# A change to a kernel

A Trainium2 kernel in raw Bass for eight cores. Each change is traced through the code before it is run; then its result is given, and at the end why.

## The inputs

From the reference program:

~~~python
D_MODEL = 1024
BATCH = 4
SEQ = 8192
DEPTH = 1
CHUNK = 64
MIX_WIDTH = D_MODEL
CONV_WIDTH = D_MODEL // 2
CONV_HEADS = 8
CONV_K = 31
GMLP_WIDTH = D_MODEL // 2
GMLP_HEADS = 8
GMLP_HEAD_DIM = GMLP_WIDTH // GMLP_HEADS
GMLP_CHUNK = 2 * CHUNK
IN_WIDTH = 2 * CONV_WIDTH + 2 * GMLP_WIDTH
D_FF = 2816
FFN_CONV_K = 3
NORM_EPS = 1e-6
LN_EPS = 1e-5
kernel_name = "hybrid_conformer_gmlp_convffn_block"
def setup_inputs(seed: int = 0) -> dict:
    key = jax.random.key(seed)
    ks = jax.random.split(key, 24)
    f32 = jnp.float32
    nrm = lambda k, s, scale: jax.random.normal(k, s, f32) * scale
    L = DEPTH
    return {
        "x": jax.random.normal(ks[0], (BATCH, SEQ, D_MODEL), f32),
        "mix_norm_g": 1.0 + nrm(ks[1], (L, D_MODEL), 0.02),
        "w_in": nrm(ks[2], (L, D_MODEL, IN_WIDTH), D_MODEL ** -0.5),
        "b_in": nrm(ks[3], (L, IN_WIDTH), 0.02),
        "conv_a_w": nrm(ks[4], (L, CONV_K, CONV_WIDTH), CONV_K ** -0.5),
        "conv_a_b": nrm(ks[5], (L, CONV_WIDTH), 0.02),
        "ln_a_g": 1.0 + nrm(ks[6], (L, CONV_WIDTH), 0.02),
        "ln_a_b": nrm(ks[7], (L, CONV_WIDTH), 0.02),
        "ln_b_g": 1.0 + nrm(ks[8], (L, GMLP_WIDTH), 0.02),
        "ln_b_b": nrm(ks[9], (L, GMLP_WIDTH), 0.02),
        "w_spatial": nrm(ks[10], (L, GMLP_HEADS, GMLP_CHUNK, GMLP_CHUNK), GMLP_CHUNK ** -0.5),
        "b_spatial": 1.0 + nrm(ks[11], (L, GMLP_HEADS, GMLP_CHUNK), 0.02),
        "w_out": nrm(ks[12], (L, MIX_WIDTH, D_MODEL), MIX_WIDTH ** -0.5),
        "ffn_norm_g": 1.0 + nrm(ks[13], (L, D_MODEL), 0.02),
        "w_up": nrm(ks[14], (L, D_MODEL, 2 * D_FF), D_MODEL ** -0.5),
        "conv_f_w": nrm(ks[15], (L, FFN_CONV_K, 2 * D_FF), FFN_CONV_K ** -0.5),
        "conv_f_b": nrm(ks[16], (L, 2 * D_FF), 0.02),
        "w_down": nrm(ks[17], (L, D_FF, D_MODEL), D_FF ** -0.5),
        "final_norm_g": 1.0 + nrm(ks[18], (D_MODEL,), 0.02),
    }
~~~

## The kernel

This version passes the check below. Parts that the changes do not touch are left out, as marked.

~~~python
import numpy as np
from contextlib import ExitStack
import concourse.bass as bass
import concourse.mybir as mybir
from concourse.bass_utils import run_bass_kernel_spmd
F32 = mybir.dt.float32
BF16 = mybir.dt.bfloat16
AF = mybir.ActivationFunctionType
ALU = mybir.AluOpType
NCORES = 8
D = 1024
SEQ = 8192
TOK = 4096
HALO = 128
TT = 512
# ... lines 16 to 18 left out
KD = D // 128
RMS_EPS = 1e-6
LN_EPS = 1e-5
NSLOT = 4
NSET = 3
NX = 3
SLOT_EL = 4608
CONV_K = 31
NPH = 4
NSH = 9
MB = TT // NPH
# ... lines 30 to 37 left out
C_CFB = C_CFW + 132
C_HM = C_CFB + 44
C_EPSR = C_HM + 1
C_EPSL = C_EPSR + 1
NV = C_EPSL + 1
U_OUT, U_UP, U_DN, U_CV, NUNIT = 4, 6, 17, 25, 29
def unit_el(u):
    return 4096 if u < U_DN else 11 * 256 if u < U_CV else 4 * NSH * 128
def unit_of(item):
    s = item[0]
    if s in ("G", "V"):
        return item[2] // 2
    if s == "B":
        return 2
    if s == "U":
        return 3
    if s == "O":
        return U_OUT + item[2] // 4
    if s == "up":
        return U_UP + item[2] // 2
    if s == "dn":
        return U_DN + 2 * item[2] + item[3]
    if s == "C":
        return U_CV + item[2]
    return None
# ... lines 63 to 100 stand in the diff
    for f in range(1, nt + 1):
        m, t = f + 1, f + 2
        mix = m <= nt
        p += [("cor", f)] if f > 1 else []
        for j in range(NFC):
# ... lines 106 to 108 left out
            if f > 1:
# ... lines 110 to 115 left out
                elif j == 7 and t <= nt:
                    p += [("x", t)]
            if mix:
                p += {
                    0: [("G", m, 0), ("G", m, 1), ("sig", m, 0), ("sig", m, 1)],
                    1: [("V", m, 0), ("glu", m, 0)],
# ... lines 122 to 151 stand in the diff
                p += [("O", m, k), ("xa", m, k)]
                p += [("y1", t, (k,))] if t <= nt else []
            p += [("sq2", m)]
        p += [("dn", f, 2, 0)]
        if mix:
            p += [("st2", m), ("r2", m), ("y2", m)]
        p += [("dn", f, 2, 1), ("xd", f, 2), ("sq3", f, range(6)), ("dn", f, 3, 0), ("dn", f, 3, 1), ("xd", f, 3)]
    p += [("sq3", nt, (6, 7)), ("st3", nt), ("r3", nt)] + [("fin", nt, k) for k in range(KD)]
    return p
def unit_uses(plan):
    uses = []
    for it in plan:
        u = unit_of(it)
        if u is not None and (u, max(it[1], 1)) not in uses:
# ... lines 166 to 169 left out
    for it in plan:
        if it[0] == "up" and n == 8:
            i, n = 0, 4
        if it[0] in ("st1", "st2", "st3", "rs", "G", "V", "B", "U", "S", "C", "O", "ME", "bh"):
# ... lines 174 to 181 left out
def n_cv(m, c):
    return (2 * c + m if m < 2 else 4 * m + c) + 1
def n_o(m, k):
    return (8 * (k // 4) + 4 * m + k % 4 if m < 2 else 8 * m + k) + 1
def n_pair(f, j):
    return (f - 1) * NFC + j
# ... lines 188 to 194 stand in the diff
    vecs_d = dt("vecs", [128, NV], F32, kind="ExternalInput").ap()
    bv_d = dt("bv", [128, 512], F32, kind="ExternalInput").ap()
    wsT_d = dt("wsT", [128, 8, 128], F32, kind="ExternalInput").ap()
    mask_d = dt("maskT", [128, 128], F32, kind="ExternalInput").ap()
# ... lines 199 to 217 stand in the diff
        ring = [sb(f"ring{i}", [128, SLOT_EL], BF16) for i in range(NSLOT)]
        xbuf = [sb(f"xb{i}", [128, KD, TT], F32) for i in range(NX)]
        y = sb("y", [128, KD, TT], BF16)
# ... lines 221 to 227 stand in the diff
        vt = sb("vt", [128, 4, 512], F32)
        vb = sb("vb", [128, 4, 512], BF16)
        st_r = sb("st_r", [128, TT], F32)
        st_mu = sb("st_mu", [128, TT], F32)
        st_t = sb("st_t", [128, TT], F32)
        st_ra = sb("st_ra", [128, TT], F32)
        g = sb("g", [128, NFC, TT], BF16)
        acc = [sb(f"acc{i}", [128, 2, TT], F32) for i in range(NSET)]
# ... lines 236 to 240 left out
        bsb = sb("bsb", [128, 4, 128], F32)
        bv = sb("bv_s", [128, 512], F32)
        vecs = sb("vecs_s", [128, NV], F32)
        onesm = sb("onesm", [128, 128], BF16)
        ones5 = sb("ones5", [128, 128], BF16)
        half = sb("half", [128, 4], F32)
        bst = sb("bst", [128, 4, 6], F32)
# ... lines 248 to 254 stand in the diff
        cvh, cuh = (t[:].rearrange("x q c -> x c q") for t in (cvh_t, cuh_t))
        ych = sb("ych", [128, KD, 4], BF16)
        mxh = sb("mxh", [128, KD, 4], BF16)
        bagh = sb("bagh", [128, 1, 2], F32)
        rsbh = sb("rsbh", [128, 1], F32)
        ps = es.enter_context(nc.psum_tensor("ps", [128, 8, 512], F32))
        y1h = g[:, 0:2, :].rearrange("p a (b t) -> p (a b) t", t=128)
        vbh = g[:, 2:3, :]
        caw = acc[0][:].rearrange("p a t -> p (a t)")[:, 0:16 * NSH * NPH].rearrange("p (g d q) -> p g d q", g=16, d=NSH)
        wsT = acc[1][:].rearrange("p a (b t) -> p (a b) t", t=128)
        maskT = acc[2][:, 0, 0:128]
        same = acc[2][:, 0, 128:160]
        vth = acc[2][:, 1:2, :]
# ... lines 268 to 278 stand in the diff
        pe_up, pe_bh, pe_dh, pe_dn = sem("pe_up"), sem("pe_bh"), sem("pe_dh"), sem("pe_dn")
        a_q1, a_q2, a_q3 = sem("a_q1"), sem("a_q2"), sem("a_q3")
        a_r1, a_r2, a_r3 = sem("a_r1"), sem("a_r2"), sem("a_r3")
        a_th, a_gu, a_gv, a_yc, a_ra, a_mx = (sem("a_th"), sem("a_gu"), sem("a_gv"), sem("a_yc"), sem("a_ra"),
                                              sem("a_mx"))
        a_uv, a_uh, a_si, a_own = sem("a_uv"), sem("a_uh"), sem("a_si"), sem("a_own")
        d_on, d_bsb, d_y1, d_yh, d_y2, d_fin = (sem("d_on"), sem("d_bsb"), sem("d_y1"), sem("d_yh"), sem("d_y2"),
                                                sem("d_fin"))
        d_a, d_vt, d_bag, d_vl, d_mb = sem("d_a"), sem("d_vt"), sem("d_bag"), sem("d_vl"), sem("d_mb")
        d_cw, d_cc, d_hc, d_var, d_ln, d_xa = (sem("d_cw"), sem("d_cc"), sem("d_hc"), sem("d_var"), sem("d_ln"),
                                               sem("d_xa"))
        d_cg, d_cv, d_xd, d_own = sem("d_cg"), sem("d_cv"), sem("d_xd"), sem("d_own")
        p_ms, p_rs, p_add, p_g = sem("p_ms"), sem("p_rs"), sem("p_add"), sem("p_g")
        block = es.enter_context(nc.Block())
        vcol = lambda c: vecs[:, c:c + 1]
        slotv = lambda sl: ring[sl][:, 0:4096].rearrange("p (k e) -> p k e", k=KD)
        width1 = lambda m: HALO if m == 0 else TT
        acols = lambda m: slice(HALO - 32, HALO) if m == 0 else slice(0, TT)
        ocols = lambda m: slice(HALO - 4, HALO) if m == 0 else slice(0, TT)
# ... lines 298 to 304 stand in the diff
        cv_of = lambda m: cvh if m == 0 else vt
        cu_of = lambda m: cuh if m == 0 else cu
        yc_of = lambda m: ych if m == 0 else y1
        mx_of = lambda m: mxh if m == 0 else mx
        x_of = lambda m: xbuf[m % NX]
        ffn_bank = lambda n: 2 * (n % 2)
        ffn_no = lambda f, i: 26 * (f - 1) + i
        def unit_done(u, m):
            if u < 2:
                return pe_v, n_a(m, 2 * u + 1)
            if u == 2:
                return pe_b, n_v(m, 3)
            if u == 3:
                return pe_u, 4 * m + 4
            if u < U_UP:
                return pe_o, n_o(m, 4 * (u - U_OUT) + 3)
            if u < U_DN:
                j = 2 * (u - U_UP) + 1
                return (pe_bh, j + 1) if m == 1 else (pe_up, 2 * n_pair(m, j) + 2)
            if u < U_CV:
                s, h = divmod(u - U_DN, 2)
                return (pe_dh, 4 * (m - 1) + s + 1) if h == 0 else (pe_dn, 8 * (m - 1) + 2 * s + 2)
            return pe_c, n_cv(m, u - U_CV)
        def pe(e):
            started = set()
            held = {}
            def weights(it):
                key = (unit_of(it), max(it[1], 1))
# ... lines 333 to 342 stand in the diff
            def bank(b, sem_read, value):
                if b in held:
                    e.wait_ge(*held[b])
                held[b] = (sem_read, value)
                return ps[:, b, :]
            for it in plan:
                s, m = it[0], it[1]
                b0 = bank_no.get(it + (0,))
                if s in ("st1", "st2", "st3"):
                    ready, rd, done, n, W, src = {
# ... lines 353 to 361 left out
                    i.then_inc(done, 1)
# ... lines 363 to 370 left out
                elif s in ("G", "V", "U"):
# ... lines 372 to 374 left out
                    cols = ocols(m) if s == "U" else acols(m)
                    W = cols.stop - cols.start
                    rd, done = {"G": (a_th, pe_g), "V": (d_a, pe_v), "U": (a_gu, pe_u)}[s]
# ... lines 378 to 383 left out
                    i.then_inc(done, 1)
# ... lines 385 to 392 left out
                elif s == "S":
                    c = it[2]
                    e.wait_ge(d_vl, m + 1)
                    o = bank(b0, d_mb, 4 * m + c + 1)
                    t0 = 124 if m == 0 else 0
                    for b in range(1 if m == 0 else 4):
                        for hh in range(2):
                            h = 2 * c + hh
                            i = e.matmul(o[64 * hh:64 * hh + 64, b * 128:(b + 1) * 128 - t0],
                                         vb_of(m)[:, b, 64 * h:64 * h + 64], wsm[:, h, t0:], start=True, stop=True)
                    i.then_inc(pe_s, 1)
                elif s == "C":
# ... lines 405 to 411 stand in the diff
                            w = ring[sl][:, (q * NSH + d) * 128:(q * NSH + d + 1) * 128]
                            if m == 0:
                                out, col = o[:, q:q + 1], aph[:, 4 * ch + q, d - 1:d]
                            else:
                                out, col = o[:, q * MB:(q + 1) * MB], aph[:, 4 * ch + q, d:d + MB]
# ... lines 417 to 423 stand in the diff
                            i = e.matmul(o[:, 0:no(m)], ones5[:], yc_of(m)[:, 4 * part + c, 0:no(m)],
                                         start=c == 0, stop=c == 3)
                    i.then_inc(pe_me, 1)
                elif s == "O":
                    k = it[2]
                    sv = slotv(weights(it))
                    if k == 0:
                        e.wait_ge(d_mb, 4 * m + 4)
# ... lines 432 to 479 left out
        def act(e):
            own = [0]
            def rsqrt(out, in_, eps, ready):
                own[0] += 1
                e.activation(out=out, in_=in_, func=AF.Ln, bias=vcol(eps), scale=1.0).then_inc(a_own, 1)
# ... lines 485 to 490 left out
            for it in plan:
                s, m = it[0], it[1]
                if s == "sq1":
# ... lines 494 to 497 left out
                    for k in range(KD):
                        if k % 4 == 0:
                            e.wait_ge(xl[m % NX][k // 4], 16 * (m // NX + 1))
                        i = e.activation(out=sq[:, k, 0:width1(m)], in_=x_of(m)[:, k, 0:width1(m)], func=AF.Square)
                    i.then_inc(a_q1, 1)
                elif s == "r1":
                    if m == 0:
                        e.wait_ge(cst, 16)
# ... lines 506 to 509 left out
                    else:
                        e.wait_ge(d_fin, 8 * (m - 3))
                    e.wait_ge(pe_r1, m + 1)
                    rsqrt(st_r[:, 0:width1(m)], ps[:, bank_no[("st1", m, 0)], 0:width1(m)], C_EPSR, a_r1)
                elif s == "sig":
# ... lines 515 to 518 left out
                    e.activation(out=th[c % 2][:, 0:na(m)], in_=ps[:, bank_no[("G", m, c, 0)], 0:na(m)],
                                 func=AF.Sigmoid, bias=vcol(C_BIN + 4 + c), scale=1.0).then_inc(a_th, 1)
                elif s == "gel":
# ... lines 522 to 525 left out
                    for c in it[3]:
                        e.wait_ge(pe_u, 4 * m + c + 1)
                        if m > 1 and c == 0:
                            e.wait_ge(a_mx, 4 * m)
                        e.activation(out=gu_of(m)[:, c, :], in_=ps[:, bank_no[("U", m, c, 0)], 0:no(m)],
                                     func=AF.Gelu, bias=vcol(C_BIN + 8 + c), scale=1.0).then_inc(a_gu, 1)
# ... lines 532 to 540 stand in the diff
                    for c in range(4) if m == 0 else (2 * h, 2 * h + 1):
                        src = cu_of(m)[:, c, :]
                        e.activation(out=yc_of(m)[:, c, :], in_=src, func=AF.Identity, bias=vcol(C_CB + c), scale=1.0)
                        i = e.activation(out=yc_of(m)[:, 4 + c, :], in_=src, func=AF.Square, bias=vcol(C_CB + c),
                                         scale=1.0)
                    i.then_inc(a_yc, 2 if m == 0 else 1)
# ... lines 547 to 549 left out
                elif s == "sil":
                    for c in range(4):
                        e.wait_ge(d_ln, 4 * m + c + 1)
# ... lines 553 to 560 stand in the diff
                    if m == 0:
                        e.wait_ge(pe_r1, min(nt, 2) + 1)
                    elif m == 1 or m == nt:
# ... lines 564 to 566 left out
                    for k in range(KD):
                        e.wait_ge(d_xa, n_o(m, k))
                        i = e.activation(out=sq[:, k, 0:no(m)], in_=x_of(m)[:, k, ocols(m)], func=AF.Square)
                    i.then_inc(a_q2, 1)
                elif s == "r2":
                    if m == 0:
                        e.wait_ge(d_y1, 8 * min(nt, 2) + 8)
# ... lines 574 to 577 left out
                    elif m > 2:
                        e.wait_ge(d_fin, 8 * (m - 2))
# ... lines 580 to 583 left out
                elif s == "up":
# ... lines 585 to 593 left out
                    e.activation(out=bbuf[q % 2][:], in_=ps[:, bb, :], func=AF.Identity, bias=0.0,
                                 scale=vcol(C_CFW + 44 + j)).then_inc(a_uv, 1)
                    e.wait_ge(pe_up, 2 * q + 2)
                    e.activation(out=acg[:, 1, :], in_=ps[:, bb + 1, :], func=AF.Identity,
                                 bias=vcol(C_CFB + NFC + j), scale=vcol(C_CFW + 88 + NFC + j)).then_inc(a_uv, 1)
# ... lines 599 to 615 left out
                elif s == "r3":
                    if m < nt:
                        e.wait_ge(d_y2, 8 * (m + 1))
                    elif nt > 1:
                        e.wait_ge(d_fin, 8 * (nt - 1))
                    e.wait_ge(pe_r3, m)
                    rsqrt(st_r[:], ps[:, bank_no[("st3", m, 0)], :], C_EPSR, a_r3)
        def dve(e):
# ... lines 624 to 643 left out
            for it in plan:
                s, m = it[0], it[1]
                if s == "y1":
# ... lines 647 to 649 left out
                    for k in it[2]:
                        e.scalar_tensor_tensor(out=y1_of(m)[:, k, :], in0=x_of(m)[:, k, 0:width1(m)],
                                               scalar=vcol(C_G1 + k), in1=st_r[:, 0:width1(m)],
                                               op0=ALU.mult, op1=ALU.mult).then_inc(d_y1, 1)
                elif s == "rs":
# ... lines 655 to 661 left out
                    mine(e.tensor_scalar(out=st_mu[:, 0:128], in0=ps[:, bank_no[("rs", c, 0)], 0:128], scalar1=512.0,
                                         scalar2=vcol(C_LBB + c), op0=ALU.mult, op1=ALU.mult))
                    own_done()
                    e.tensor_tensor(out=bsb[:, c, :], in0=bsb[:, c, :], in1=st_mu[:, 0:128],
                                    op=ALU.add).then_inc(d_bsb, 1)
                    e.wait_ge(d_bsb, c + 1)
                elif s == "glu":
                    c = it[2]
# ... lines 670 to 693 stand in the diff
                                    op=ALU.add).then_inc(d_vt, 1)
                elif s == "bn":
                    b = it[2]
# ... lines 697 to 701 left out
                elif s == "vln":
                    e.wait_ge(p_rs, m + 1)
                    bg, rs = (bagh, rsbh) if m == 0 else (bag, rsb)
# ... lines 705 to 710 left out
                elif s == "mb":
# ... lines 712 to 719 left out
                    else:
                        blk = lambda t: t.rearrange("p (b t) -> p b t", t=128)
                        mine(e.scalar_tensor_tensor(out=blk(tmp), in0=blk(pp), scalar=vcol(C_LBG + c),
                                                    in1=bsb[:, c:c + 1, :].to_broadcast([128, 4, 128]),
                                                    op0=ALU.mult, op1=ALU.add))
                    own_done()
                    e.tensor_tensor(out=mx_of(m)[:, 4 + c, :], in0=tmp, in1=gu_of(m)[:, c, :],
                                    op=ALU.mult).then_inc(d_mb, 1)
                elif s == "cw":
                    ch = it[1]
                    n = use_no[(U_CV + ch, 1)]
# ... lines 731 to 737 stand in the diff
                            out=w, in0=caw[:, 4 * ch + q, :, :].unsqueeze(3).to_broadcast([128, NSH, NPH, 32]),
                            in1=same.unsqueeze(1).unsqueeze(1).to_broadcast([128, NSH, NPH, 32]), op=ALU.mult)
                    i.then_inc(d_cw, 1)
                elif s == "cev":
                    ch = it[2]
                    e.wait_ge(pe_c, n_cv(m, ch))
                    if ch == 0:
                        e.wait_ge(d_vl, m + 1)
# ... lines 746 to 753 stand in the diff
                    mine(e.tensor_copy(out=st_mu[:, 0:W], in_=ps[:, bank_no[("ME", m, 0)], 0:W]))
                    own_done()
                    mine(e.tensor_tensor(out=st_t[:, 0:W], in0=st_mu[:, 0:W], in1=st_mu[:, 0:W], op=ALU.mult))
                    own_done()
                    e.tensor_tensor(out=st_t[:, 0:W], in0=ps[:, bank_no[("ME", m, 1)], 0:W], in1=st_t[:, 0:W],
                                    op=ALU.subtract).then_inc(d_var, 1)
# ... lines 760 to 769 stand in the diff
                    e.wait_ge(a_ra, m + 1)
                    for c in range(4):
                        e.wait_ge(d_own, own[0] - 3 + c)
                        e.tensor_tensor(out=cu_of(m)[:, c, :], in0=cu_of(m)[:, c, :], in1=st_ra[:, 0:W],
                                        op=ALU.mult).then_inc(d_ln, 1)
# ... lines 775 to 780 left out
                elif s == "y2":
                    e.wait_ge(a_r2, m + 1)
                    if m == 0:
# ... lines 784 to 788 left out
                        e.tensor_scalar(out=yh[:], in0=yh[:], scalar1=vcol(C_HM), scalar2=None,
                                        op0=ALU.mult).then_inc(d_yh, 1)
                    else:
                        for k in range(KD):
                            e.scalar_tensor_tensor(out=y[:, k, :], in0=x_of(m)[:, k, :], scalar=vcol(C_G2 + k),
                                                   in1=st_r[:], op0=ALU.mult, op1=ALU.mult).then_inc(d_y2, 1)
# ... lines 795 to 797 left out
                elif s == "up":
# ... lines 799 to 818 left out
                    e.scalar_tensor_tensor(out=acg[:, 1, 1:TT], in0=ps[:, bb + 1, 0:TT - 1], scalar=tap(1, 1),
                                           in1=acg[:, 1, 1:TT], op0=ALU.mult, op1=ALU.add).then_inc(d_cv, 1)
# ... lines 821 to 828 left out
                elif s == "fin":
                    k = it[2]
                    e.wait_ge(a_r3, m)
                    xk = x_of(m)[:, k, :]
                    e.scalar_tensor_tensor(out=xk, in0=xk, scalar=vcol(C_G3 + k), in1=st_r[:],
                                           op0=ALU.mult, op1=ALU.mult).then_inc(d_fin, 1)
        def pool(e):
            def gate(q, j):
                acg = acc[q % NSET]
# ... lines 838 to 851 stand in the diff
                    e.wait_ge(d_bag, n_v(m, nb - 1))
                    if m == 0:
                        e.wait_ge(p_ms, 1)
                    var = bg[:, :, 1]
                    e.tensor_scalar(out=var, in0=var, scalar1=LN_EPS, scalar2=1.0, op0=ALU.add,
                                    op1=ALU.mult).then_inc(p_ms, 1)
                    e.wait_ge(p_ms, m + 2)
                    e.tensor_tensor(out=rs[:], in0=var, in1=half[:, 0:nb], op=ALU.pow).then_inc(p_rs, 1)
                elif s == "up":
# ... lines 861 to 864 left out
                    e.tensor_tensor(out=ag[:, 1:TT], in0=ag[:, 1:TT], in1=bbuf[q % 2][:, 0:TT - 1],
                                    op=ALU.add).then_inc(p_add, 1)
                    if j > 0:
                        gate(q - 1, j - 1)
# ... lines 869 to 956 stand in the diff
        block.gpsimd(pool)
        block.sync(sp)
    return nc
def _host_inputs(x, mix_norm_g, w_in, b_in, conv_a_w, conv_a_b, ln_a_g, ln_a_b, ln_b_g, ln_b_b,
                 w_spatial, b_spatial, w_out, ffn_norm_g, w_up, conv_f_w, conv_f_b, w_down, final_norm_g):
    f = lambda v: np.asarray(v, dtype=np.float32)
    x = f(x)
    col = lambda v, n: f(v).reshape(n, 128).T
    vecs = np.zeros((128, NV), np.float32)
# ... lines 966 to 981 left out
    caw = np.zeros((NPH, 32, 16, NSH, NPH), np.float32)
# ... lines 983 to 989 left out
    def unit(mat, starts):
        cols = np.concatenate([np.arange(s, s + 128) for s in starts])
# ... lines 992 to 997 left out
    common = {
        "wio": wio, "wup": wup, "wdn": wdn,
        "bv": np.ascontiguousarray(np.broadcast_to(f(b_in[0])[None, 1536:2048], (128, 512))),
        "wsT": np.ascontiguousarray(f(w_spatial[0]).transpose(2, 0, 1)),
        "maskT": np.triu(np.ones((128, 128), np.float32)),
        "bs": np.ascontiguousarray(np.repeat(f(b_spatial[0]), 64, axis=0).reshape(4, 128, 128).transpose(1, 0, 2)),
        "caw": np.ascontiguousarray(caw.reshape(128, 16, NSH, NPH)),
        "same": np.tile(np.eye(32, dtype=np.float32), (NPH, 1)),
    }
    in_maps = []
# ... lines 1008 to 1021 stand in the diff
def kernel(**inputs):
    in_maps = _host_inputs(**inputs)
    nc = build_nc()
    res = run_bass_kernel_spmd(nc, in_maps, core_ids=list(range(NCORES)))
# ... lines 1026 to 1030 stand in the diff
~~~

## The check

Each version is built for the chip and then run in the instruction-level simulator with its race detector on. The run must end, and the outputs must be finite and agree with the reference within bounds. A version can fail by a data race, a semaphore race, a deadlock, NaN or inf, wrong values, a read of memory that it has not written, or a refusal by the build. The simulator fills memory that was never written with NaN and refuses most reads of bytes that still belong to an earlier tile.

## Change 1, to the kernel above

~~~diff
--- before.py
+++ after.py
@@ -63,38 +63,38 @@
 def make_plan(nt):
     p = []
     both = (0, 1)
-    p += [("sq1", 0), ("st1", 0), ("r1", 0), ("y1", 0, range(8)), ("sq1", 1), ("st1", 1), ("r1", 1), ("y1", 1, range(8))]
+    p += [("sq1", 0), ("st1", 0), ("r1", 0), ("y1", 0, range(8))]
+    p += [("rs", c) for c in range(4)]
+    p += [("sq1", 1), ("st1", 1), ("r1", 1), ("y1", 1, range(8))]
     for c in (0, 2):
         for m in both:
             p += [("G", m, c), ("G", m, c + 1), ("sig", m, c), ("sig", m, c + 1)]
             p += [("V", m, c), ("V", m, c + 1), ("glu", m, c), ("glu", m, c + 1)]
-        p += [("keep", c // 2)]
-    p += [("rs", c) for c in range(4)]
-    p += [("ain", 0), ("ain", 1)]
+    p += [("ainw", 1), ("cw", 0), ("cw", 1)]
     p += [("B", 0, 0), ("vb", 0, 0), ("B", 1, 0), ("vb", 1, 0), ("B", 1, 1), ("vb", 1, 1), ("B", 1, 2), ("vb", 1, 2),
-          ("B", 1, 3), ("vb", 1, 3), ("keep", 2)]
-    p += [("U", 0, c) for c in range(4)] + [("U", 1, c) for c in range(4)] + [("keep", 3)]
+          ("B", 1, 3), ("vb", 1, 3)]
+    p += [("ainr", 1)]
+    p += [("U", 0, c) for c in range(4)] + [("U", 1, c) for c in range(4)]
     p += [("gel", 0, (0,), range(4)), ("gel", 1, range(4), range(4))]
-    p += [("cw", 0), ("cw", 1)]
-    p += [("bn", 0, 0), ("rstd", 0), ("bn", 1, 0), ("bn", 1, 1), ("bn", 1, 2), ("bn", 1, 3), ("rstd", 1)]
-    p += [("vln", 0), ("vln", 1), ("cw", 2), ("cw", 3)]
+    p += [("cw", 2), ("bn", 0, 0), ("rstd", 0), ("bn", 1, 0), ("bn", 1, 1), ("bn", 1, 2), ("bn", 1, 3), ("rstd", 1)]
+    p += [("cw", 3), ("vln", 0), ("vln", 1)]
     p += [("C", 0, 0), ("C", 1, 0), ("cev", 0, 0), ("cev", 1, 0), ("C", 0, 1), ("C", 1, 1), ("cev", 0, 1), ("cev", 1, 1)]
+    p += [("bkw", 1, 0)]
+    p += [("C", 0, 2), ("C", 1, 2), ("cev", 0, 2), ("cev", 1, 2), ("C", 0, 3), ("C", 1, 3), ("cev", 0, 3), ("cev", 1, 3)]
     p += [("S", m, c) for m in both for c in range(4)] + [("mb", m, c) for m in both for c in range(4)]
-    p += [("back", 1, 0)]
-    p += [("C", 0, 2), ("C", 1, 2), ("cev", 0, 2), ("cev", 1, 2), ("C", 0, 3), ("C", 1, 3), ("cev", 0, 3), ("cev", 1, 3)]
-    p += [("back", 0, 0), ("back", 1, 1)]
+    p += [("bkw", 1, 1), ("bkr", 1, 0), ("bkw", 0, 0), ("bkr", 1, 1), ("bkr", 0, 0)]
     if nt >= 2:
-        p += [("x", 2), ("sq1", 2)]
-    p += [("ylc", 0, 0), ("ME", 0), ("ylc", 1, 0), ("ylc", 1, 1), ("ME", 1)]
-    if nt >= 2:
-        p += [("st1", 2), ("r1", 2)]
+        p += [("x", 2)]
+    p += [("ylc", 1, 0), ("ylc", 1, 1), ("ylc", 0, 0), ("ME", 0), ("ME", 1)]
     p += [("lna", 0), ("ra", 0), ("lnb", 0), ("sil", 0), ("lna", 1), ("ra", 1), ("lnb", 1), ("sil", 1)]
     if nt >= 2:
-        p += [("y1", 2, range(8)), ("hcp", 2)]
+        p += [("sq1", 2)]
     for u in (0, 4):
         for m in both:
             for k in range(u, u + 4):
                 p += [("O", m, k), ("xa", m, k)]
+    if nt >= 2:
+        p += [("st1", 2), ("r1", 2), ("y1", 2, range(8)), ("hcp", 2)]
     p += [("sq2", 0), ("st2", 0), ("r2", 0), ("y2", 0), ("sq2", 1), ("st2", 1), ("r2", 1), ("y2", 1)]
     if nt >= 3:
         p += [("x", 3)]
@@ -122,30 +122,30 @@
                     2: [("V", m, 1), ("glu", m, 1)],
                     3: [("G", m, 2), ("G", m, 3), ("sig", m, 2), ("sig", m, 3)],
                     4: [("V", m, 2), ("glu", m, 2)],
-                    5: [("V", m, 3), ("glu", m, 3), ("ain", m)],
-                    6: [("B", m, 0), ("vb", m, 0)],
+                    5: [("V", m, 3), ("glu", m, 3)],
+                    6: [("B", m, 0), ("vb", m, 0), ("ainw", m)],
                     7: [("B", m, 1), ("vb", m, 1)],
-                    8: [("U", m, 0), ("U", m, 1), ("gel", m, (0, 1), (0, 1))],
+                    8: [("ainr", m), ("U", m, 0), ("U", m, 1), ("gel", m, (0, 1), (0, 1))],
                     9: [("B", m, 2), ("vb", m, 2), ("bn", m, 0), ("bn", m, 1)],
                     10: [("B", m, 3), ("vb", m, 3)],
                     11: [("U", m, 2), ("U", m, 3), ("gel", m, (2, 3), (2, 3))],
-                    12: [("bn", m, 2), ("bn", m, 3), ("rstd", m)],
-                    13: [("vln", m), ("C", m, 0), ("cev", m, 0)],
+                    12: [("bn", m, 2), ("bn", m, 3), ("rstd", m), ("C", m, 0)],
+                    13: [("vln", m), ("cev", m, 0), ("C", m, 1), ("cev", m, 1)],
                     14: [("S", m, 0), ("S", m, 1), ("mb", m, 0), ("mb", m, 1)],
-                    15: [("C", m, 1), ("cev", m, 1)],
-                    16: [("S", m, 2), ("S", m, 3), ("mb", m, 2), ("mb", m, 3), ("back", m, 0)],
-                    17: [("C", m, 2), ("cev", m, 2)],
-                    18: [("C", m, 3), ("cev", m, 3), ("back", m, 1)],
-                    20: [("ylc", m, 0)],
-                    21: [("ylc", m, 1)],
+                    15: [("bkw", m, 0), ("C", m, 2), ("cev", m, 2)],
+                    16: [("S", m, 2), ("S", m, 3), ("mb", m, 2), ("mb", m, 3), ("bkr", m, 0)],
+                    17: [("C", m, 3), ("cev", m, 3)],
+                    18: [("bkw", m, 1), ("ylc", m, 0)],
+                    19: [("bkr", m, 1)],
+                    20: [("ylc", m, 1)],
                 }.get(j, [])
         p += [("sq1", t)] if t <= nt else []
-        p += [("dn", f, 0, 0), ("dn", f, 0, 1), ("xd", f, 0)]
+        p += [("dn", f, 0, 0), ("dn", f, 1, 0), ("dn", f, 0, 1), ("xd", f, 0)]
         if mix:
             p += [("ME", m)]
             p += [("st1", t), ("r1", t)] if t <= nt else []
             p += [("lna", m), ("ra", m), ("lnb", m), ("sil", m)]
-        p += [("dn", f, 1, 0), ("dn", f, 1, 1), ("xd", f, 1)]
+        p += [("dn", f, 1, 1), ("xd", f, 1)]
         if mix:
             p += [("hcp", t)] if t <= nt else []
             for k in range(KD):
@@ -188,7 +188,8 @@
 def build_nc(nt=NT):
     nc = bass.Bass("TRN2", target_bir_lowering=False)
     dt = nc.dram_tensor
-    xT = dt("xT", [D, HALO + nt * TT], F32, kind="ExternalInput").ap()
+    x0_d = dt("x0", [128, KD, HALO], F32, kind="ExternalInput").ap()
+    xt_d = dt("xt", [nt, 128, KD, TT], F32, kind="ExternalInput").ap()
     wio_d = dt("wio", [U_UP, 128, 4096], F32, kind="ExternalInput").ap()
     wup_d = dt("wup", [U_DN - U_UP, 128, 4096], F32, kind="ExternalInput").ap()
     wdn_d = dt("wdn", [U_CV - U_DN, 128, 2816], F32, kind="ExternalInput").ap()
@@ -199,19 +200,28 @@
     bs_d = dt("bs", [128, 4, 128], F32, kind="ExternalInput").ap()
     caw_d = dt("caw", [128, 16, NSH, NPH], F32, kind="ExternalInput").ap()
     same_d = dt("same", [128, 32], F32, kind="ExternalInput").ap()
-    outT = dt("outT", [D, nt * TT], F32, kind="ExternalOutput").ap()
+    out_d = dt("out", [nt, 128, KD, TT], F32, kind="ExternalOutput").ap()
     kept_d = [dt(f"kept{u}", [128, unit_el(u)], BF16, kind="Internal").ap() for u in range(NUNIT)]
-    xT_v = xT.rearrange("(k p) t -> p k t", p=128)
-    outT_v = outT.rearrange("(k p) t -> p k t", p=128)
+    abn_d = dt("abn", [NPH, 32, 16, 8 + MB], BF16, kind="Internal").ap()
+    cbn_d = dt("cbn", [2, NPH, 128, 2, MB], F32, kind="Internal").ap()
+    cbh_d = dt("cbh", [128, NPH, 4], F32, kind="Internal").ap()
     plan = make_plan(nt)
     uses = unit_uses(plan)
     use_no = {key: n for n, key in enumerate(uses)}
     bank_no = psum_banks(plan)
-    wl_val, loaded = {}, [0] * NSLOT
+    cast_val, keep_val, load_val = {}, {}, {}
+    casts, keeps, loads = [0] * NSLOT, [0] * NSLOT, [0] * NSLOT
     for n, (u, m) in enumerate(uses):
-        if m > 1 or U_OUT <= u < U_CV:
-            loaded[n % NSLOT] += 16
-            wl_val[n] = loaded[n % NSLOT]
+        sl = n % NSLOT
+        if m > 1:
+            loads[sl] += 16
+            load_val[n] = loads[sl]
+        else:
+            keeps[sl] += 16
+            keep_val[n] = keeps[sl]
+            if u < U_CV:
+                casts[sl] += 16
+                cast_val[n] = casts[sl]
     with ExitStack() as es:
         sem = lambda name: es.enter_context(nc.semaphore(name))
         sb = lambda name, shape, dtp: es.enter_context(nc.sbuf_tensor(name, shape, dtp))
@@ -221,7 +231,7 @@
         y1 = sb("y1", [128, KD, TT], BF16)
         mx = sb("mx", [128, KD, TT], BF16)
         sq = sb("sq", [128, KD, TT], BF16)
-        a = sb("a", [128, 4, NPH, MB], BF16)
+        a = sb("a", [128, 4, NPH, 8 + MB], BF16)
         aph = sb("aph", [128, 16, 8 + MB], BF16)
         th = [sb(f"th{i}", [128, TT], F32) for i in range(2)]
         cu = sb("cu", [128, 4, TT], F32)
@@ -248,7 +258,6 @@
         bag = sb("bag", [128, 4, 2], F32)
         rsb = sb("rsb", [128, 4], F32)
         yh = sb("yh", [128, KD, 2], BF16)
-        ah = sb("ah", [128, 4, NPH, 8], BF16)
         guh = sb("guh", [128, 4, 4], F32)
         cvh_t = sb("cvh", [128, 4, 4], F32)
         cuh_t = sb("cuh", [128, 4, 4], F32)
@@ -268,11 +277,12 @@
         cst, cst2 = sem("cst"), sem("cst2")
         xl = [[sem(f"xl{i}{h}") for h in range(2)] for i in range(NX)]
         wl = [sem(f"wl{i}") for i in range(NSLOT)]
-        wc = [sem(f"wc{i}") for i in range(4)]
-        wk = [sem(f"wk{i}") for i in range(8)]
-        wd = {u: sem(f"wd{u}") for u in range(U_OUT, U_CV)}
-        s_ain, s_ainh, s_bk, s_bkh = sem("s_ain"), sem("s_ainh"), [sem("s_bk0"), sem("s_bk1")], sem("s_bkh")
-        ost = [sem(f"ost{k}") for k in range(KD)]
+        wc = [sem(f"wc{i}") for i in range(NSLOT)]
+        wk = [sem(f"wk{i}") for i in range(NSLOT)]
+        s_ainw, s_ain = sem("s_ainw"), sem("s_ain")
+        s_bkw, s_bk = [sem("s_bkw0"), sem("s_bkw1")], [sem("s_bk0"), sem("s_bk1")]
+        s_bkhw, s_bkh = sem("s_bkhw"), sem("s_bkh")
+        ost = [sem(f"ost{i}") for i in range(4)]
         pe_r1, pe_r2, pe_r3, pe_rs = sem("pe_r1"), sem("pe_r2"), sem("pe_r3"), sem("pe_rs")
         pe_g, pe_v, pe_b, pe_u, pe_s = sem("pe_g"), sem("pe_v"), sem("pe_b"), sem("pe_u"), sem("pe_s")
         pe_c, pe_me, pe_o = sem("pe_c"), sem("pe_me"), sem("pe_o")
@@ -298,7 +308,7 @@
         na = lambda m: 32 if m == 0 else TT
         no = lambda m: 4 if m == 0 else TT
         y1_of = lambda m: y1h if m == 0 else y1
-        a_of = lambda m: ah if m == 0 else a
+        a_of = lambda m: a[:, :, :, 0:8] if m == 0 else a[:, :, :, 8:8 + MB]
         vt_of = lambda m: vth if m == 0 else vt
         vb_of = lambda m: vbh if m == 0 else vb
         gu_of = lambda m: guh if m == 0 else cu
@@ -333,10 +343,10 @@
                 n = use_no[key]
                 if key not in started:
                     started.add(key)
-                    if n in wl_val:
-                        e.wait_ge(wl[n % NSLOT], wl_val[n])
-                    elif key[0] < U_OUT:
-                        e.wait_ge(wc[key[0]], 16)
+                    if n in load_val:
+                        e.wait_ge(wl[n % NSLOT], load_val[n])
+                    elif n in cast_val:
+                        e.wait_ge(wc[n % NSLOT], cast_val[n])
                     else:
                         e.wait_ge(d_cw, key[0] - U_CV + 1)
                 return n % NSLOT
@@ -405,7 +415,7 @@
                     ch = it[2]
                     sl = weights(it)
                     if ch == 0:
-                        e.wait_ge(*((s_ainh, 256) if m == 0 else (s_ain, 256 * m)))
+                        e.wait_ge(s_ain, 16 * max(m, 1))
                     o = bank(b0, d_cc, n_cv(m, ch))
                     for q in range(4):
                         for d in range(1 if m == 0 else 0, NSH):
@@ -417,7 +427,7 @@
                             i = e.matmul(out, w, col, start=d == (1 if m == 0 else 0), stop=d == NSH - 1)
                     i.then_inc(pe_c, 1)
                 elif s == "ME":
-                    e.wait_ge(a_yc, 2 * m + 2)
+                    e.wait_ge(a_yc, 2 * max(m, 1) + 2)
                     for part in range(2):
                         o = bank(bank_no[it + (part,)], d_var, m + 1)
                         for c in range(4):
@@ -532,9 +542,9 @@
                 elif s == "ylc":
                     h = it[2]
                     if m == 0:
-                        e.wait_ge(s_bkh, 256)
+                        e.wait_ge(s_bkh, 16)
                     else:
-                        e.wait_ge(s_bk[h], 256 * m)
+                        e.wait_ge(s_bk[h], 16 * m)
                     if h == 0:
                         e.wait_ge(pe_u, 4 * m + 4)
                         e.wait_ge(pe_b, n_v(m, 0 if m == 0 else 3))
@@ -553,8 +563,8 @@
                         if m == 0:
                             out, in_ = mxh[:, c, :], cuh[:, c, :]
                         else:
-                            out = mx[:, c, :].rearrange("p (m q) -> p q m", q=NPH)
-                            in_ = cu[:, c, :].rearrange("p (q m) -> p q m", q=NPH)
+                            out = mx[:, c, :].rearrange("p (m q) -> p m q", q=NPH)
+                            in_ = cu[:, c, :].rearrange("p (q m) -> p m q", q=NPH)
                         e.activation(out=out, in_=in_, func=AF.Silu, bias=vcol(C_LAB + c),
                                      scale=vcol(C_LAG + c)).then_inc(a_mx, 1)
                 elif s == "sq2":
@@ -670,24 +680,23 @@
                     e.wait_ge(pe_v, n_a(m, c))
                     e.wait_ge(a_th, n_a(m, c))
                     if m >= 2:
-                        e.wait_ge(s_ain, 256 * (m - 1))
-                    pm = lambda t: t.rearrange("x (m p) -> x m p", p=NPH)
-                    i = e.scalar_tensor_tensor(out=a_of(m)[:, c, :, :].rearrange("x p m -> x m p"),
-                                               in0=pm(ps[:, bank_no[("V", m, c, 0)], 0:na(m)]),
+                        e.wait_ge(d_hc, m - 1)
+                    pm = lambda t: t.rearrange("x (m p) -> x p m", p=NPH)
+                    ac = a_of(m)[:, c, :, :]
+                    i = e.scalar_tensor_tensor(out=ac, in0=pm(ps[:, bank_no[("V", m, c, 0)], 0:na(m)]),
                                                scalar=vcol(C_BIN + c), in1=pm(th[c % 2][:, 0:na(m)]),
                                                op0=ALU.add, op1=ALU.mult)
                     if m == 0:
                         mine(i)
                         own_done()
-                        i = e.tensor_scalar(out=ah[:, c, :, :], in0=ah[:, c, :, :], scalar1=vcol(C_HM), scalar2=None,
-                                            op0=ALU.mult)
+                        i = e.tensor_scalar(out=ac, in0=ac, scalar1=vcol(C_HM), scalar2=None, op0=ALU.mult)
                     i.then_inc(d_a, 1)
                 elif s == "vb":
                     b = it[2]
                     e.wait_ge(pe_b, n_v(m, b))
                     if m >= 2 and b == 0:
-                        e.wait_ge(s_bk[0], 256 * (m - 1))
-                        e.wait_ge(s_bk[1], 256 * (m - 1))
+                        e.wait_ge(s_bkw[0], 64 * (m - 1))
+                        e.wait_ge(s_bkw[1], 64 * (m - 1))
                     if m == 0:
                         e.wait_ge(cst2, 96)
                     e.tensor_tensor(out=vt_of(m)[:, b, :], in0=ps[:, bank_no[("B", m, b, 0)], :], in1=bv[:],
@@ -731,7 +740,7 @@
                     sl = n % NSLOT
                     e.wait_ge(cst2, 96)
                     e.wait_ge(*unit_done(*uses[n - NSLOT]))
-                    e.wait_ge(wk[uses[n - NSLOT][0]], 16)
+                    e.wait_ge(wk[sl], keep_val[n - NSLOT])
                     for q in range(4):
                         w = ring[sl][:, q * NSH * 128:(q + 1) * NSH * 128].rearrange("x (d p c) -> x d p c", d=NSH, p=NPH)
                         i = e.tensor_tensor(
@@ -746,8 +755,8 @@
                     e.tensor_copy(out=cv_of(m)[:, ch, :],
                                   in_=ps[:, bank_no[("C", m, ch, 0)], 0:no(m)]).then_inc(d_cc, 1)
                 elif s == "hcp":
-                    e.wait_ge(pe_c, 4 * m)
-                    e.tensor_copy(out=aph[:, :, 0:8], in_=aph[:, :, MB:MB + 8]).then_inc(d_hc, 1)
+                    e.wait_ge(s_ainw, 64 * (m - 1))
+                    e.tensor_copy(out=a[:, :, :, 0:8], in_=a[:, :, :, MB:MB + 8]).then_inc(d_hc, 1)
                 elif s == "lna":
                     W = no(m)
                     e.wait_ge(pe_me, m + 1)
@@ -760,10 +769,10 @@
                 elif s == "lnb":
                     W = no(m)
                     if m == 0:
-                        e.wait_ge(s_bkh, 256)
+                        e.wait_ge(s_bkh, 16)
                     else:
                         for h in range(2):
-                            e.wait_ge(s_bk[h], 256 * m)
+                            e.wait_ge(s_bk[h], 16 * m)
                     for c in range(4):
                         mine(e.scalar_tensor_tensor(out=cu_of(m)[:, c, :], in0=cu_of(m)[:, c, :], scalar=vcol(C_CB + c),
                                                     in1=st_mu[:, 0:W], op0=ALU.add, op1=ALU.subtract))
@@ -838,14 +847,27 @@
                 e.wait_ge(a_si, q + 1)
                 e.wait_ge(d_cv, q + 1)
                 e.tensor_tensor(out=g[:, j, :], in0=acg[:, 0, :], in1=acg[:, 1, :], op=ALU.mult).then_inc(p_g, 1)
-            for u in range(U_OUT):
-                e.dma_start(out=ring[u][:, 0:4096], in_=wio_d[u]).then_inc(wc[u], 16)
+            cast = [0]
+            def casts(upto):
+                while cast[0] < min(upto + 1, len(uses)):
+                    n = cast[0]
+                    cast[0] += 1
+                    if n not in cast_val:
+                        continue
+                    u, sl = uses[n][0], n % NSLOT
+                    if n >= NSLOT:
+                        e.wait_ge(*unit_done(*uses[n - NSLOT]))
+                        if n - NSLOT in keep_val:
+                            e.wait_ge(wk[sl], keep_val[n - NSLOT])
+                    src = wio_d[u] if u < U_UP else wup_d[u - U_UP] if u < U_DN else wdn_d[u - U_DN]
+                    e.dma_start(out=ring[sl][:, 0:unit_el(u)], in_=src).then_inc(wc[sl], 16)
+            casts(NSLOT - 1)
             e.memset(half[:], -0.5).then_inc(p_ms, 1)
-            for u in range(U_OUT, U_CV):
-                src = wio_d[u] if u < U_UP else wup_d[u - U_UP] if u < U_DN else wdn_d[u - U_DN]
-                e.dma_start(out=kept_d[u], in_=src).then_inc(wd[u], 16)
             for it in plan:
                 s, m = it[0], it[1]
+                u = unit_of(it)
+                if u is not None:
+                    casts(use_no[(u, max(m, 1))] + NSLOT - 1)
                 if s == "rstd":
                     nb = 1 if m == 0 else 4
                     bg, rs = (bagh, rsbh) if m == 0 else (bag, rsb)
@@ -869,88 +891,103 @@
                     if j == NFC - 1:
                         gate(q, j)
         def sp(e):
-            moved = [4]
-            def moves(upto):
-                while moved[0] < min(upto + 1, len(uses)):
-                    n = moved[0]
-                    moved[0] += 1
-                    if n not in wl_val:
+            nk, nl = [0], [0]
+            def keep(upto):
+                while nk[0] < min(upto + 1, len(uses)):
+                    n = nk[0]
+                    nk[0] += 1
+                    if n not in keep_val:
                         continue
                     u, sl = uses[n][0], n % NSLOT
-                    if U_OUT <= u < U_CV:
-                        if uses[n][1] == 1:
-                            e.wait_ge(wd[u], 16)
+                    if n in cast_val:
+                        e.wait_ge(wc[sl], cast_val[n])
                     else:
-                        if uses[n][1] == 2:
-                            e.wait_ge(wk[u if u < U_OUT else 4 + u - U_CV], 16)
-                    pu, pm = uses[n - NSLOT]
-                    e.wait_ge(*unit_done(pu, pm))
-                    if pm == 1 and pu >= U_CV:
-                        e.wait_ge(wk[4 + pu - U_CV], 16)
+                        e.wait_ge(d_cw, u - U_CV + 1)
+                    e.dma_start(out=kept_d[u], in_=ring[sl][:, 0:unit_el(u)]).then_inc(wk[sl], 16)
+            def load(upto):
+                while nl[0] < min(upto + 1, len(uses)):
+                    n = nl[0]
+                    nl[0] += 1
+                    if n not in load_val:
+                        continue
+                    (u, m), sl = uses[n], n % NSLOT
+                    if m == 2:
+                        first = use_no[(u, 1)]
+                        e.wait_ge(wk[first % NSLOT], keep_val[first])
+                    e.wait_ge(*unit_done(*uses[n - NSLOT]))
+                    if n - NSLOT in keep_val:
+                        e.wait_ge(wk[sl], keep_val[n - NSLOT])
                     e.dma_start(out=ring[sl][:, 0:unit_el(u)], in_=kept_d[u]).then_inc(wl[sl], 16)
             def load_x(m):
-                c0, W = (0, HALO) if m == 0 else (HALO + (m - 1) * TT, TT)
+                W = HALO if m == 0 else TT
+                src = x0_d if m == 0 else xt_d[m - 1]
                 for h in range(2):
                     if m == 3:
                         e.wait_ge(d_yh, 1)
                     elif m > 3:
-                        for k in range(4 * h, 4 * h + 4):
-                            e.wait_ge(ost[k], 16 * (m - 3))
+                        for i in (2 * h, 2 * h + 1):
+                            e.wait_ge(ost[i], 16 * (m - 3))
                     e.dma_start(out=x_of(m)[:, 4 * h:4 * h + 4, 0:W],
-                                in_=xT_v[:, 4 * h:4 * h + 4, c0:c0 + W]).then_inc(xl[m % NX][h], 16)
-            e.dma_start(out=vecs[:], in_=vecs_d).then_inc(cst, 16)
+                                in_=src[:, 4 * h:4 * h + 4, :]).then_inc(xl[m % NX][h], 16)
             load_x(0)
             load_x(1)
-            for o, i in ((bv[:], bv_d), (wsT, wsT_d), (maskT, mask_d), (bsb[:], bs_d), (caw, caw_d), (same, same_d)):
+            e.dma_start(out=vecs[:], in_=vecs_d).then_inc(cst, 16)
+            for o, i in ((caw, caw_d), (same, same_d), (wsT, wsT_d), (maskT, mask_d), (bsb[:], bs_d), (bv[:], bv_d)):
                 e.dma_start(out=o, in_=i).then_inc(cst2, 16)
-            seen = 0
             for it in plan:
                 s, m = it[0], it[1]
                 u = unit_of(it)
-                if u is not None and use_no[(u, max(m, 1))] >= seen:
-                    moves(seen + NSLOT - 1)
-                    seen += 1
-                if s == "keep":
-                    e.wait_ge(wc[m], 16)
-                    e.dma_start(out=kept_d[m], in_=ring[m][:, 0:4096]).then_inc(wk[m], 16)
-                elif s == "cw":
-                    e.wait_ge(d_cw, m + 1)
-                    e.dma_start(out=kept_d[U_CV + m], in_=ring[use_no[(U_CV + m, 1)] % NSLOT][:]).then_inc(wk[4 + m], 16)
-                elif s == "x":
+                if u is not None:
+                    n = use_no[(u, max(m, 1))]
+                    keep(n + 1)
+                    load(n + NSLOT - 1)
+                if s == "x":
                     load_x(m)
-                elif s == "ain":
+                elif s == "ainw":
                     e.wait_ge(d_a, n_a(m, 3))
                     if m >= 2:
-                        e.wait_ge(d_hc, m - 1)
-                    cols = slice(0, 8) if m == 0 else slice(8, 8 + MB)
+                        e.wait_ge(s_ain, 16 * (m - 1))
+                    for q in range(4):
+                        e.dma_start(out=abn_d.rearrange("p c (h q) m -> q c h p m", q=4)[q],
+                                    in_=a[32 * q:32 * q + 32, :, :, :]).then_inc(s_ainw, 16)
+                elif s == "ainr":
+                    e.wait_ge(s_ainw, 64 * m)
+                    if m >= 2:
+                        e.wait_ge(pe_c, 4 * m)
+                    e.dma_start(out=aph[:], in_=abn_d.rearrange("p c g m -> (p c) g m")).then_inc(s_ain, 16)
+                elif s == "bkw":
+                    h = it[2]
+                    if m == 0:
+                        e.wait_ge(d_cc, n_cv(0, 3))
+                        for p in range(NPH):
+                            e.dma_start(out=cbh_d.rearrange("(q c) p h -> p c q h", q=4)[p],
+                                        in_=cvh_t[32 * p:32 * p + 32, :, :]).then_inc(s_bkhw, 16)
+                        continue
+                    e.wait_ge(d_cc, n_cv(m, 2 * h + 1))
+                    if m >= 2:
+                        e.wait_ge(s_bk[h], 16 * (m - 1))
                     for p in range(NPH):
-                        for q in range(4):
-                            e.dma_start(out=aph[32 * p:32 * p + 32, q::4, cols],
-                                        in_=a_of(m)[32 * q:32 * q + 32, :, p, :]).then_inc(s_ainh if m == 0 else s_ain, 16)
-                elif s == "back":
+                        e.dma_start(out=cbn_d[h, p].rearrange("(q c) h m -> c h q m", q=4),
+                                    in_=vt[32 * p:32 * p + 32, 2 * h:2 * h + 2, :].rearrange(
+                                        "c h (q m) -> c h q m", q=4)).then_inc(s_bkw[h], 16)
+                elif s == "bkr":
                     h = it[2]
                     if m == 0:
-                        e.wait_ge(d_cc, n_cv(0, 3))
-                        done = s_bkh
-                    else:
-                        chs, done = slice(2 * h, 2 * h + 2), s_bk[h]
-                        e.wait_ge(d_cc, n_cv(m, 2 * h + 1))
-                        e.wait_ge(d_mb, 4 * m + 2 * h + 2)
-                    split = lambda t: t.rearrange("x c (a m) -> x c a m", a=4)
-                    for p in range(NPH):
-                        for q in range(4):
-                            if m == 0:
-                                out, in_ = cuh_t[32 * q:32 * q + 32, p, :], cvh_t[32 * p:32 * p + 32, q, :]
-                            else:
-                                out = split(cu[32 * q:32 * q + 32, chs, :])[:, :, p, :]
-                                in_ = split(vt[32 * p:32 * p + 32, chs, :])[:, :, q, :]
-                            e.dma_start(out=out, in_=in_).then_inc(done, 16)
+                        e.wait_ge(s_bkhw, 64)
+                        e.dma_start(out=cuh_t[:], in_=cbh_d).then_inc(s_bkh, 16)
+                        continue
+                    e.wait_ge(s_bkw[h], 64 * m)
+                    e.wait_ge(d_mb, 4 * m + 2 * h + 2)
+                    e.dma_start(out=cu[:, 2 * h:2 * h + 2, :].rearrange("x h (p m) -> x h p m", p=NPH),
+                                in_=cbn_d[h].rearrange("p x h m -> x h p m")).then_inc(s_bk[h], 16)
                 elif s == "fin":
                     k = it[2]
-                    e.wait_ge(d_fin, 8 * (m - 1) + k + 1)
-                    e.dma_start(out=outT_v[:, k, (m - 1) * TT:m * TT], in_=x_of(m)[:, k, :]).then_inc(ost[k], 16)
-            for k in range(KD):
-                e.wait_ge(ost[k], 16 * nt)
+                    if k % 2:
+                        e.wait_ge(d_fin, 8 * (m - 1) + k + 1)
+                        e.dma_start(out=out_d[m - 1][:, k - 1:k + 1, :],
+                                    in_=x_of(m)[:, k - 1:k + 1, :]).then_inc(ost[k // 2], 16)
+            for i in range(4):
+                e.wait_ge(ost[i], 16 * nt)
         block.tensor(pe)
         block.scalar(act)
         block.vector(dve)
@@ -1008,14 +1045,15 @@
     for c in range(NCORES):
         b, half = divmod(c, 2)
         t0 = half * TOK
-        xt = np.zeros((D, HALO + TOK), np.float32)
-        xt[:, HALO:] = x[b, t0:t0 + TOK, :].T
+        rows = lambda t: t.T.reshape(KD, 128, -1).transpose(1, 0, 2)
+        x0 = np.zeros((128, KD, HALO), np.float32)
         v = vecs.copy()
         if half:
-            xt[:, :HALO] = x[b, t0 - HALO:t0, :].T
+            x0[:] = rows(x[b, t0 - HALO:t0, :])
             v[:, C_HM] = 1.0
         m = dict(common)
-        m["xT"] = xt
+        m["x0"] = x0
+        m["xt"] = np.stack([rows(x[b, t:t + TT, :]) for t in range(t0, t0 + TOK, TT)])
         m["vecs"] = v
         in_maps.append(m)
     return in_maps
@@ -1026,5 +1064,5 @@
     out = np.empty((4, SEQ, D), np.float32)
     for c in range(NCORES):
         b, half = divmod(c, 2)
-        out[b, half * TOK:(half + 1) * TOK, :] = res.results[c]["outT"].T
+        out[b, half * TOK:(half + 1) * TOK, :] = res.results[c]["out"].transpose(0, 3, 2, 1).reshape(TOK, D)
     return out
~~~

### Trace

1. Hunks in order.
 - `make_plan`: `rs` moves before `sq1` 1. `keep` goes, and `ain` and `back` become `ainw`/`ainr` and `bkw`/`bkr`. `cw`, `ylc`, `st1` 2 and `hcp` 2 move. `dn f 1 0` goes before `dn f 0 1`.
 - DRAM: `x0`, `xt`, `out`, and the bounce tensors `abn`, `cbn`, `cbh`.
 - Weights: `cast_val`, `keep_val`, `load_val`, with per-slot `wc`, `wk`, `wl`.
 - SBUF: `a` gains 8 halo columns and `ah` goes.
 - Waits on `s_ain`, `s_bk`, `a_yc`, `d_hc`. `glu`, `hcp` and `sil` get new views.
 - Pool casts into the ring; SP keeps, loads and bounces; the host layouts follow.

2. Space. `a` grows by 4·4·8·2 = 256 bytes per partition, and `ah` was 4·4·8·2 = 256 bytes. The total is unchanged.

3. `glu` views. For m = 0, `na` is 32, so `"x (m p) -> x p m"` gives [4, 8], matching `a[:, c, :, 0:8]`. For m ≥ 1 it gives [4, 128], matching columns 8 to 135. The halo mask multiplies in place after `own_done()`. Shapes and order match the old `ah` and `a`.

4. Does the bounce through `abn` reproduce `aph`? Write q sends `a[32q+c, h, p, m]` to `abn[p, c, 4h+q, m]`. The read puts (p c) on partitions, so `aph[32p+c, 4h+q, m]`. The removed line wrote `aph[32p.., q::4]` from `a[32q.., :, p]`, the same map. Partitions stay in dim 0 on both SBUF sides.

5. Order on that path.
 - Four writes of 16 give 64 per m. `ainw` 1 waits `d_a` for (1, 3), the last `glu` of both halves. `ainr` waits 64·m in full, as the Trainium skill's DMA page requires where several DMAs share a count and one reads what another wrote.
 - `ainr` 2 waits `pe_c` 8, which is all eight C items of m = 0 and 1; m = 3 waits 12.
 - `ainw` m waits `s_ain` 16(m-1) before overwriting `abn`. PE waits 16 for m = 0 and 1, then 16m.

6. Halo carry. `hcp` 2 waits `s_ainw` 64, so both the writes of `a` and the DMA reads of it are over. It copies 128:136 to 0:8, which do not overlap. `glu` 2 waits `d_hc` 1 before rewriting columns 8 to 135. `ainw` 2 sees the halo through `d_a`. In loop f, `hcp` t waits 64·(f+1), and `ainw` f+1 was issued at j = 6. Each later m has the same chain.

7. Back path. `cbn[h, p, 32q+c, h', m] = vt[32p+c, 2h+h', 128q+m]`, and the read places it at `cu[32q+c, 2h+h', 128p+m]`, as the old split did. For m = 0, `cbh[32q+c, p, :] = cvh_t[32p+c, q, :]`, again the old copy.
 - `bkw` waits `d_cc` 4 for (1, h = 0). `bkr` waits 64·m and `d_mb` 6 or 8 for m = 1, so `gu` in those two `cu` chunks has been read.
 - `vb` m now waits `s_bkw` instead of `s_bk`. It overwrites `vt`, whose only DMA reader is `bkw`, so that is the right semaphore. `cbn` reuse waits `s_bk[h]` 16(m-1).

8. `ylc` order is now (1,0), (1,1), (0,0), so `a_yc` runs 1, 2, 4. ME 0 and ME 1 both wait 4, and ME 2 waits 6. ME 0 therefore cannot start on a count made by m = 1.

9. Ring in the prologue. Uses are n0–n3 = units 0–3, n4–n7 = C0–C3, n8 and n9 = O. Pool casts n0–n3 at once.
 - `cw` 0 writes slot 0 after `unit_done(0)` and `wk[0]` 16. SP issued `keep(1)` at the first G, so that count comes.
 - SP at U does `keep(4)`, waiting `d_cw` 1; `cw` 0 stands earlier in the plan. At C0 it needs `d_cw` 2, at C1 3, at C2 4, and all four `cw` precede C.
 - Pool casts n8 at C1: it waits `pe_c` 2 and `wk[0]` for n4. PE waits `wc[0]` 32. Consecutive casts of one slot are separated by `unit_done`, so no count mixes.

10. Could Pool stall `up` for ever through `casts`? In f = 1, Pool at j = 8 (unit 10) casts n+3 = unit 12, whose slot predecessor is unit 2 of m = 2. Its wait is B(2,3), at j = 10. Pool has then added through pair 7 and gated through pair 6.
 - PE needs the ffn banks of pair 8, read by ACT and DVE at item 8. `acc` set 8%3 = 2 needs gate 5 and set 0 needs gate 6, both done; `bbuf` of pairs 8 and 9 needs adds 6 and 7, done.
 - B(2,3) needs a rotating bank whose earlier reader lies at j ≤ 8. ACT reaches `gel` at j = 8 if its silu trails a pair, as Pool's `gate(q - 1, j - 1)` suggests. ACT's silu lines are left out, so no cycle is shown, and some risk remains.
 - At j = 4 the wait is V(2,3) at j = 5, an easier case. At j = 10, n+3 is C1 of m = 2, a load, which Pool skips.

11. SP loads. `load` waits the first keep in full when m = 2, and that keep comes earlier in SP's own stream. SP at j = 8 in f ≥ 2 may wait for B(m,3) at j = 10; its `ainr` follows, needed only by C at j = 12. `bkr` at j = 16 and 19 precede `ylc` at 18 and 20. No cycle appears.

12. `dn` order. The unit waits stay monotone: `pe_dh` counts s = 0 then 1, and `pe_dn` counts 0 then 1. The groups of s = 0 and s = 1 are now open together. The PSUM page says a second `first_mm` in one bank and quadrant would clear the first group's bits. `ffn_bank` alternates 0 and 2 by parity, with `ffn_no` spaced 26 = 22 + 4 per f, so s = 0 and s = 1 fall on separate pairs; the `dn` body itself is left out.

13. Moved early items. `rs` reads `vecs` on DVE after `y1` 0, which follows `r1` 0 and its `cst` 16; its mask waits are left out. `cst2` still totals 96. `sq2` 0 waits `pe_r1` 3, and `st1` 2 precedes it. `sil` iterates p, m, q on both sides, the same pairing as before.

14. Output and x. `ost[i]` covers k = 2i and 2i+1, and SP waits `d_fin` for the odd k, so both chunks are final. `load_x` h waits 2h and 2h+1. The host's `transpose(0, 3, 2, 1)` gives token, k, p, so feature 128k + p. `rows` is its inverse.

15. New DMA operands have matching shapes: [32,4,4,136], [32,2,4,128], [128,2,4,128]. Only Pool casts dtype, as the DMA page requires. Four-dimensional DRAM patterns are new; the Trainium skill does not say that a DMA refuses them.

16. No fault was followed to a failure. The riskiest new access is Pool's cast into a live ring slot, closed by `e.wait_ge(*unit_done(*uses[n - NSLOT]))` and the `wk` wait. The remaining doubts are a Pool stall turning into a cycle and a build limit on pattern dimensions. The forecast is a pass.

Verdict before the run: it passes the check (chance of passing: 74 in 100).

### Result

The version passed the check.

## Why change 1 passed

A near version read memory that it had not written, or went out of bounds:

~~~text
RuntimeError: Attempt to read data for sbuf tensor ych (id: 52) accessed memory that's uninitialized
~~~

From that version to this one:

~~~diff
--- before.py
+++ after.py
@@ -428,5 +428,5 @@
                     i.then_inc(pe_c, 1)
                 elif s == "ME":
-                    e.wait_ge(a_yc, 2 * m + 2)
+                    e.wait_ge(a_yc, 2 * max(m, 1) + 2)
                     for part in range(2):
                         o = bank(bank_no[it + (part,)], d_var, m + 1)
~~~

The easiest place to break was the first `ME` after `ylc` was reordered. The plan now runs `("ylc", 1, 0), ("ylc", 1, 1), ("ylc", 0, 0), ("ME", 0), ("ME", 1)`. The code ends each `ylc` with `i.then_inc(a_yc, 2 if m == 0 else 1)`, so the count runs 1, 2, 4.

The near version kept `e.wait_ge(a_yc, 2 * m + 2)`. For m = 0 that asks for 2, which the two halves of tile 1 already supply. PE may then read `yc_of(0)`, that is `ych`, before `ylc` 0 has written it. The message names `ych` as uninitialized. It does not name the reader, but the only line that differs between the two versions is the wait in `ME`, and `ME` holds the only printed read of that buffer.

`2 * max(m, 1) + 2` makes `ME` 0 and `ME` 1 both wait for 4, which includes `ylc` 0. `ME` 2 still waits for 6. In the kernel before the change, `("ylc", 0, 0), ("ME", 0)` came first, so the count 2 could only mean tile 0.

The rule comes from the code: where one engine's compute instructions make all the increments of a semaphore, as ACT's do on `a_yc`, a count proves that the first so many came, in the order the plan now gives them. How the near version would behave on a chip is not run.

The trace in hindsight. Step 8 decided it: counts 1, 2, 4, and `ME` 0 "cannot start on a count made by m = 1". That is exactly what the near version lacked, although step 16 ranked the Pool cast as riskier.

Step 15 is false in "Four-dimensional DRAM patterns are new": the earlier kernel already loaded `caw_d`, shaped `[128, 16, NSH, NPH]`; the bounce's strided patterns are what is new.

Step 10 rested on left-out ACT lines, step 12 on a left-out `dn` body, and step 13 on left-out `rs` waits. The pass settles, for the build and simulator, the Pool-stall doubt and the pattern-dimension doubt. It settles nothing about the chip.

To carry over. When a change reorders producers that share one counting semaphore, list the running count in the new order and check that each wait value still implies its own producer's increment.
